# A change to a kernel

A Trainium2 kernel in raw Bass. Each change is traced through the code before it is run; then its result is given, and at the end why.

## The inputs

From the reference program:

~~~python
D_MODEL = 1024
BATCH = 1
SEQ = 256
DEPTH = 1
CONV_DIM = D_MODEL
CONV_WIDTH = 3
N_HEADS = 16
HEAD_DIM = 64
ATTN_DIM = N_HEADS * HEAD_DIM
MOBA_BLOCK = 256
TOP_BLOCKS = 3
Q_CHUNK = 32
ROPE_THETA = 10000.0
IN_PROJ_DIM = 3 * CONV_DIM + 3 * ATTN_DIM + 2 * D_MODEL
N_EXPERTS = 32
TOP_K = 4
D_FF = D_MODEL
SWIGLU_LIMIT = 7.0
SWIGLU_ALPHA = 1.702
MOE_BLOCK = 128
EPS = 1e-5
kernel_name = "hybrid_gated_conv_moba_moe_block"
_drawn_inputs = setup_inputs
def setup_inputs(seed: int = 0) -> dict:
    key = jax.random.key(seed)
    ks = jax.random.split(key, 16)
    f32 = jnp.float32
    nrm = lambda k, shape, fan_in: jax.random.normal(k, shape, f32) * (fan_in ** -0.5)
    return {
        "x": jax.random.normal(ks[0], (BATCH, SEQ, D_MODEL), f32),
        "norm_mix_g": 1.0 + 0.02 * jax.random.normal(ks[1], (D_MODEL,), f32),
        "w_in": nrm(ks[2], (D_MODEL, IN_PROJ_DIM), D_MODEL),
        "conv_w": nrm(ks[3], (CONV_WIDTH, CONV_DIM), CONV_WIDTH),
        "w_conv_out": nrm(ks[4], (CONV_DIM, D_MODEL), CONV_DIM),
        "w_attn_out": nrm(ks[5], (ATTN_DIM, D_MODEL), ATTN_DIM),
        "w_out": nrm(ks[6], (D_MODEL, D_MODEL), D_MODEL),
        "norm_ffn_g": 1.0 + 0.02 * jax.random.normal(ks[7], (D_MODEL,), f32),
        "router_w": nrm(ks[8], (D_MODEL, N_EXPERTS), D_MODEL),
        "router_b": 0.01 * jax.random.normal(ks[9], (N_EXPERTS,), f32),
        "w_gate_up": nrm(ks[10], (N_EXPERTS, D_MODEL, 2 * D_FF), D_MODEL),
        "b_gate_up": 0.02 * jax.random.normal(ks[11], (N_EXPERTS, 2 * D_FF), f32),
        "w_down": nrm(ks[12], (N_EXPERTS, D_FF, D_MODEL), D_FF),
        "b_down": 0.02 * jax.random.normal(ks[13], (N_EXPERTS, D_MODEL), f32),
        "norm_final_g": 1.0 + 0.02 * jax.random.normal(ks[14], (D_MODEL,), f32),
    }
def setup_inputs(seed=0):
    import zlib
    import numpy as np
    out = dict(_drawn_inputs(seed))
    spreads = {}
    factors = {'b_gate_up': 5.658, 'b_down': 6.434, 'norm_final_g': 2.879}
    for name, (base, spread) in spreads.items():
        noise = np.random.default_rng([zlib.crc32(name.encode()), seed]).standard_normal(out[name].shape)
        drawn = base * np.exp(spread * noise) if base else spread * noise
        out[name] = __import__('jax').numpy.asarray(drawn.astype(out[name].dtype))
    for name, factor in factors.items():
        out[name] = (out[name] * factor).astype(out[name].dtype)
    return out
~~~

## The kernel

This version passes the check below. Parts that the changes do not touch are left out, as marked.

~~~python
from contextlib import ExitStack
import numpy as np
import concourse.bass as bass
from concourse import mybir
F32 = mybir.dt.float32
F32R = mybir.dt.float32r
I32 = mybir.dt.int32
ALU = mybir.AluOpType
ACT = mybir.ActivationFunctionType
AX_X = mybir.AxisListType.X
P = 128
D = 1024
SEQ = 256
HEADS = 16
HEAD_DIM = 64
EXPERTS = 32
TOP_K = 4
D_FF = 1024
EPS = 1e-5
SWIGLU_LIMIT = 7.0
SWIGLU_ALPHA = 1.702
ROPE_THETA = 10000.0
SCALE = HEAD_DIM ** -0.5
KC = D // P
TT = SEQ // P
HALF = 512
PAIRS = HEADS // 2
COLS = 256
UNIT = KC * COLS
RING = 8
AHEAD = 2
SLOTS = 64
FIRST_SLOT = 0
PASSES = (FIRST_SLOT + SEQ + SLOTS - 1) // SLOTS
MASKED = -3.0e38
BUSY_START, BUSY_FEAT, BUSY_LAST, BUSY_STEP, BUSY_TOP, BUSY_SLOTS = 30, 8, 6, 3, 8, 4
ROUTE_STEPS = 2
GROUPS = [("q", 3 * D), ("k", 4 * D), ("v", 5 * D), ("conv_c", D), ("conv_x", 2 * D), ("conv_b", 0),
          ("gate_conv", 6 * D), ("gate_attn", 7 * D)]
PER_GROUP = D // COLS
IN_UNITS = [(g, i, c0 + i * COLS) for g, c0 in GROUPS for i in range(PER_GROUP)]
OUT_UNITS = [(g, i, i * COLS) for g in ("conv_out", "attn_out", "w_out") for i in range(PER_GROUP)]
MIX_UNITS = IN_UNITS + OUT_UNITS
N_MIX = len(MIX_UNITS)
ATTN_FROM = 3 * PER_GROUP
GU_UNITS = KC
DOWN_UNITS = KC // 2
EXPERT_UNITS = GU_UNITS + DOWN_UNITS
LATE = 6
OWN = 3
FIRST_EXPERTS = 3
PAD = -3.4e38
TAKEN = 3.4e38
BY_ACT = ("q", "k", "v", "conv_c", "gate_conv", "gate_attn")
TABLE = {}
# ... lines 56 to 60 left out
TABLE_COLS = _at
def constants():
    t = np.zeros((P, TABLE_COLS), np.float32)
    def put(name, a):
        lo, hi = TABLE[name]
        t[:, lo:hi] = a
# ... lines 67 to 71 left out
    half = HEAD_DIM // 2
# ... lines 73 to 78 left out
def build(nc, x, table, norm_mix_g, w_in, conv_w, w_conv_out, w_attn_out, w_out, norm_ffn_g, router_w,
          router_b, w_gate_up, b_gate_up, w_down, b_down, norm_final_g, out):
    with ExitStack() as ctx:
        def sb(name, shape, dt=F32):
            return ctx.enter_context(nc.sbuf_tensor(name, shape, dt))
        def sem(name):
            return ctx.enter_context(nc.semaphore(name))
        ring = sb("ring", [P, RING, UNIT])
        with ExitStack() as mixing:
            def early(name, shape):
                return mixing.enter_context(nc.sbuf_tensor(name, shape, F32R))
# ... lines 90 to 98 left out
        g_fin = sb("g_fin", [P, D])
        tab = sb("tab", [P, TABLE_COLS])
        h_tok = sb("h_tok", [P, TT, D])
        n_tok = sb("n_tok", [P, TT, D])
# ... lines 103 to 108 left out
        g_mix = sb("g_mix", [P, KC])
# ... lines 110 to 112 left out
        stat = sb("stat", [P, 8])
# ... lines 114 to 134 left out
        def tb(name, lo=0, n=None):
            a, b = TABLE[name]
            return tab[:, a + lo:(b if n is None else a + lo + n)]
# ... lines 138 to 146 left out
        n_feat = conv
        square = area_b[:, 0:D]
        def part(area, at, n):
            return area[:, at:at + n]
# ... lines 151 to 156 left out
        final = part(area_a, 0, TT * D).rearrange("p (t c) -> p t c", t=TT)
# ... lines 158 to 163 left out
        ps = ctx.enter_context(nc.psum_tensor("ps", [P, 8, HALF], F32))
        GATE, UP, Y0, Y1 = 0, 1, 2, 3
        ACT_T, SCAT_T, XG, XG_T = GATE, UP, Y0, Y1
        LOGITS, LOGITS_T, COUNTS, SPARE_BANK = 7, 0, 1, 6
        table_in = sem("table_in")
        x_in = [sem(f"x_in{t}") for t in range(TT)]
        gain_in = sem("gain_in")
        small_in = sem("small_in")
        bias_in = sem("bias_in")
        slot_in = [sem(f"slot_in{i}") for i in range(RING)]
        unit_used = sem("unit_used")
        taken_act = sem("taken_act")
        taken_dve = sem("taken_dve")
        hi_done = sem("hi_done")
        lo_dve = sem("lo_dve")
        lo_pool = sem("lo_pool")
        full_ready = sem("full_ready")
        a_hi_ready = sem("a_hi_ready")
        a_lo_ready = sem("a_lo_ready")
        a_lo_dve = sem("a_lo_dve")
        b_hi_ready = sem("b_hi_ready")
        b_lo_ready = sem("b_lo_ready")
        own_in = [sem(f"own_in{i}") for i in range(OWN)]
# ... lines 187 to 194 left out
        meaned = sem("meaned")
        rooted = sem("rooted")
        normed = sem("normed")
        flipped = sem("flipped")
        feat_ready = sem("feat_ready")
        roped = sem("roped")
        scored = sem("scored")
# ... lines 202 to 230 left out
        scattered = sem("scattered")
        summed = sem("summed")
        final_squared = sem("final_squared")
        final_meaned = sem("final_meaned")
        final_rooted = sem("final_rooted")
        final_step = sem("final_step")
        weighted = sem("weighted")
        final_ready = sem("final_ready")
        stored = sem("stored")
        block = ctx.enter_context(nc.Block())
        def wait_unit(eng, n):
            eng.wait_ge(slot_in[n % RING], 16 * (n // RING + 1))
        own = (area_d[:, 0:UNIT], q_feat[:].rearrange("p c s -> p (c s)"),
               area_c[:].rearrange("p c s -> p (c s)")[:, 0:UNIT])
        def ring_place(n):
            return ring[:, n % RING, :], slot_in[n % RING], 16 * (n // RING + 1)
        def own_place(i, loads):
            return own[i], own_in[i], 16 * loads
        def late_place(i, loads):
            return ring_late[:, i, :], late_in[i], 16 * loads
        BUFFERS = RING + OWN + LATE
        FIRST_PLACES = ([ring_place(N_MIX + i) for i in range(RING)] + [own_place(i, 1) for i in range(OWN)]
                        + [late_place(i, 1) for i in range(LATE)]
                        + [ring_place(N_MIX + RING + i) for i in range(RING)]
                        + [own_place(i, 2) for i in range(OWN)] + [late_place(i, 2) for i in range(LATE)]
                        + [ring_place(N_MIX + 2 * RING + i) for i in range(RING)])[:FIRST_EXPERTS * EXPERT_UNITS]
        def place(it, u):
            if isinstance(it, int) and it < FIRST_EXPERTS:
                return FIRST_PLACES[it * EXPERT_UNITS + u]
            buf, landed, value = FIRST_PLACES[(FIRST_EXPERTS - 1) * EXPERT_UNITS + u]
            return buf, landed, it * 16 + (value - 16 * (FIRST_EXPERTS - 1))
        def wait_expert_unit(eng, it, u):
            _, landed, value = place(it, u)
            eng.wait_ge(landed, value)
        def taken(n):
            by_act = MIX_UNITS[n][0] in BY_ACT
            count = sum((m[0] in BY_ACT) == by_act for m in MIX_UNITS[:n + 1])
            return (taken_act if by_act else taken_dve), count
        def expert_passes(eng, start, body, finish, begun=0, end=None):
            start(0)
            with eng.Fori(begun, EXPERTS) as e:
                body(0, e)
            finish(0)
            eng.wait_ge(route_step, ROUTE_STEPS)
            count = eng.value_load(most_i[0:1, 0:1], min_val=0, max_val=2 * SEQ)
            with eng.If(count > SLOTS):
                with eng.Fori(1, PASSES) as r:
                    start(r)
                    with eng.Fori(0, EXPERTS) as e:
                        body(r, e)
                    finish(r)
                if end is not None:
                    end()
        @block.sync
        def _(sp):
            mix_dram = {"conv_out": w_conv_out, "attn_out": w_attn_out, "w_out": w_out}
            def load_unit(n):
                name, _, c0 = MIX_UNITS[n]
                src = mix_dram.get(name, w_in)[:, c0:c0 + COLS].rearrange("(k p) n -> p k n", p=P)
                if n >= RING:
                    sp.wait_ge(lo_dve, n - RING + 1)
                    sp.wait_ge(lo_pool, n - RING + 1)
                sp.dma_start(ring[:, n % RING, :].rearrange("p (k n) -> p k n", k=KC), src).then_inc(
                    slot_in[n % RING], 16)
            for t in range(TT):
                sp.dma_start(h_tok[:, t, :], x[t * P:(t + 1) * P, :]).then_inc(x_in[t], 16)
            load_unit(0)
            sp.dma_start(tab[:], table).then_inc(table_in, 16)
            sp.dma_start(g_mix[:], norm_mix_g).then_inc(gain_in, 16)
            load_unit(1)
            sp.dma_start(taps[:], conv_w).then_inc(small_in, 16)
            sp.dma_start(r_w[:], router_w.rearrange("(k p) e -> p k e", p=P)).then_inc(small_in, 16)
            sp.dma_start(r_b[:], router_b.partition_broadcast(P)).then_inc(small_in, 16)
            sp.dma_start(g_ffn[:], norm_ffn_g.partition_broadcast(P)).then_inc(small_in, 16)
            for n in range(2, N_MIX):
                load_unit(n)
            def load_expert_unit(it, e, u):
                buf, landed, _ = place(it, u)
                if u < GU_UNITS:
                    src = w_gate_up[bass.ds(e, 1), u * P:(u + 1) * P, :].rearrange("e p n -> (e p) n")
                else:
                    src = w_down[bass.ds(e, 1), :, :].rearrange(
                        "e (h c p) n -> c p (e h) n", h=2, c=DOWN_UNITS)[u - GU_UNITS]
                    buf = buf.rearrange("p (h n) -> p h n", h=2)
                sp.dma_start(buf, src).then_inc(landed, 16)
            def start(r):
                if not isinstance(r, int):
                    return
                def load_first(i):
                    load_expert_unit(i // EXPERT_UNITS, i // EXPERT_UNITS, i % EXPERT_UNITS)
                sp.wait_ge(attn_taken, PAIRS)
                load_first(RING)
                sp.wait_ge(a_hi_ready, 5)
                sp.wait_ge(a_lo_ready, 3)
                load_first(RING + 1)
                for i in range(RING):
                    sp.wait_ge(lo_dve, N_MIX + i - RING + 1)
                    sp.wait_ge(lo_pool, N_MIX + i - RING + 1)
                    load_first(i)
                sp.wait_ge(b_hi_ready, 8)
                sp.wait_ge(b_lo_ready, 8)
                load_first(RING + 2)
                sp.wait_ge(unit_used, N_MIX)
                for i in range(RING + OWN, FIRST_EXPERTS * EXPERT_UNITS):
                    if i >= BUFFERS:
                        sp.wait_ge(unit_used, N_MIX + i - BUFFERS + 1)
                    load_first(i)
            def body(r, e):
                it = r * EXPERTS + e
                for u in range(EXPERT_UNITS):
                    sp.wait_ge(unit_used, it * EXPERT_UNITS + (N_MIX + u + 1 - EXPERT_UNITS))
                    load_expert_unit(it, e, u)
            def finish(r):
                for q in range(2 * TT):
                    t, n = q // 2, q % 2
                    cols = slice(n * HALF, (n + 1) * HALF)
                    sp.wait_ge(final_ready, r * (2 * TT) + (q + 1))
                    sp.dma_start(out[t * P:(t + 1) * P, cols], final[:, t, cols]).then_inc(stored, 16)
            def end():
                sp.wait_ge(stored, PASSES * 2 * TT * 16)
# ... lines 351 to 353 left out
        def _(pool):
            def lo_half(n):
                pool.wait_ge(hi_done, n + 1)
                pool.tensor_tensor(w_lo[:, n % AHEAD, UNIT // 2:], ring[:, n % RING, UNIT // 2:],
                                   w_hi[:, n % AHEAD, UNIT // 2:].bitcast(F32), ALU.subtract).then_inc(lo_pool, 1)
            pool.memset(weight_t[:], 0.0).then_inc(weight_zeroed, 1)
            pool.memset(area_a[:], 0.0).then_inc(zeroed, 1)
            pool.memset(area_c[:, :, 0:2], 0.0).then_inc(zeroed, 1)
            pool.memset(logit[:, :, EXPERTS:], PAD).then_inc(zeroed, 1)
            lo_half(0)
            for b in range(2):
                pool.wait_ge(a_hi_ready, b + 1)
                two = slice(2 * b, 2 * b + 2)
                pool.tensor_tensor(a_lo[:, two, :], n_feat[:, two, :], a_hi[:, two, :].bitcast(F32),
                                   ALU.subtract).then_inc(a_lo_ready, 1)
            lo_half(1)
            for n in range(N_MIX):
                name, i, _ = MIX_UNITS[n]
                if n == N_MIX - PER_GROUP:
                    pool.wait_ge(unit_used, n)
                    pool.memset(b_gu[:], 0.0).then_inc(bias_zeroed, 1)
                    pool.memset(b_dn[:], 0.0).then_inc(bias_zeroed, 1)
                    pool.wait_ge(bias_zeroed, 2)
                    pool.dma_start(b_gu[0:EXPERTS, :], b_gate_up).then_inc(bias_in, 16)
                    pool.dma_start(b_dn[0:EXPERTS, :], b_down).then_inc(bias_in, 16)
                    pool.dma_start(g_fin[:], norm_final_g.partition_broadcast(P)).then_inc(bias_in, 16)
                if n == N_MIX - 1:
                    pool.wait_ge(*taken(n - PER_GROUP))
                    pool.memset(y_sb[:, 0, :], 0.0).then_inc(y0_ready, 1)
                    pool.memset(y_sb[:, 1, :], 0.0).then_inc(y1_ready, 1)
                    pool.memset(scat_sb, 0.0).then_inc(scat_ready, 1)
                if n + AHEAD < N_MIX:
                    lo_half(n + AHEAD)
                if name == "conv_b":
                    pool.wait_ge(b_hi_ready, i + 1)
                    two = slice(2 * i, 2 * i + 2)
                    pool.tensor_tensor(b_lo[:, two, :], conv[:, two, :], b_hi[:, two, :].bitcast(F32),
                                       ALU.subtract).then_inc(b_lo_ready, 1)
                if n == len(IN_UNITS) - 1:
                    pool.wait_ge(a_hi_ready, 5)
                    pool.tensor_tensor(a_lo[:], q_feat[:], a_hi[:].bitcast(F32), ALU.subtract).then_inc(a_lo_ready, 1)
        @block.tensor
        def _(pe):
            def keep_busy(count, operand=tb("ident")):
                for _ in range(count):
                    pe.matmul(ps[:, SPARE_BANK, 0:P], operand, operand, start=True, stop=True)
            def flip(i):
                for c in range(2 * i, 2 * i + 2):
                    for t in range(TT):
                        at = (c % 2) * SEQ + t * P
                        mm = pe.transpose(ps[:, 2 + c // 2, at:at + P], n_tok[:, t, c * P:(c + 1) * P], tb("ident"))
                mm.then_inc(flipped, 1)
            def part_logits(i):
                pe.wait_ge(feat_ready, i + 1)
                for k in range(2 * i, 2 * i + 2):
                    rows = slice((k % 4) * EXPERTS, (k % 4 + 1) * EXPERTS)
                    mm = pe.matmul(ps[rows, LOGITS, 0:SEQ], r_w[:, k, :], n_feat[:, k, :], start=(k < 4),
                                   stop=(k >= 4), skip_group_check=True)
                return mm
            def project(n):
                name, i, _ = MIX_UNITS[n]
                bank = n % 2
                w_parts = [w[:, n % AHEAD, :].rearrange("p (k n) -> p k n", k=KC) for w in (w_hi, w_lo)]
                x_parts = (b_hi, b_lo) if name in ("conv_out", "w_out") else (a_hi, a_lo)
                pe.wait_ge(lo_dve, n + 1)
                pe.wait_ge(lo_pool, n + 1)
                if n >= 2:
                    pe.wait_ge(*taken(n - 2))
                for m in range(2):
                    for k in range(KC):
                        if name == "w_out" and i == 0 and m == 0 and k % 2 == 0:
                            pe.wait_ge(b_lo_ready, 5 + k // 2)
                        if n == 0 and m == 0 and k % 2 == 0:
                            pe.wait_ge(*((a_lo_ready, k // 2 + 1) if k < KC // 2 else (a_lo_dve, k // 2 - 1)))
                        for wp, xp in ((0, 0), (0, 1), (1, 0)):
                            w, src = w_parts[wp], x_parts[xp]
                            if name in ("v", "w_out"):
                                left_op, right_op = src[:, k, m * P:(m + 1) * P], w[:, k, :]
                            else:
                                left_op, right_op = w[:, k, m * P:(m + 1) * P], src[:, k, :]
                            mm = pe.matmul(ps[:, bank, m * COLS:(m + 1) * COLS], left_op, right_op,
                                           start=(k == 0 and wp + xp == 0), stop=(k == KC - 1 and wp == 1))
                mm.then_inc(unit_used, 1)
            def score(j):
                pe.wait_ge(roped, PER_GROUP + j // 2 + 1)
                if j >= 1:
                    pe.wait_ge(exp_done, j)
                pe.matmul(ps[:, 2, 0:SEQ].rearrange("p (h s) -> p h s", h=2), q_feat[:, j, 0:P],
                          k_feat[:, j, :, 0:P], start=True, stop=True)
                mm = pe.matmul(ps[:, 3, :].rearrange("p (h s) -> p h s", h=2), q_feat[:, j, P:SEQ],
                               k_feat[:, j, :, :], start=True, stop=True)
                mm.then_inc(scored, 1)
            def flip_prob(j):
                pe.wait_ge(prob_ready, j + 1)
                if j >= 1:
                    pe.wait_ge(prob_t_ready, j)
                for h in range(2):
                    for b in range(3):
                        mm = pe.transpose(ps[:, 4 + h, b * P:(b + 1) * P], prob[:, h, b * P:(b + 1) * P],
                                          tb("ident"))
                mm.then_inc(prob_flipped, 1)
            def attend(j):
                pe.wait_ge(prob_t_ready, j + 1)
                if j == 0:
                    pe.wait_ge(*taken(ATTN_FROM - 1))
                else:
                    pe.wait_ge(attn_taken, j)
                for kt in range(2):
                    for h in range(2):
                        v = n_tok[:, kt, j * P + h * HEAD_DIM:j * P + (h + 1) * HEAD_DIM]
                        lo = kt * P
                        mm = pe.matmul(ps[h * HEAD_DIM:(h + 1) * HEAD_DIM, 6, lo:SEQ], v,
                                       prob_t[:, h, 2 * lo:2 * lo + SEQ - lo], start=(kt == 0), stop=(kt == 1),
                                       skip_group_check=True)
                mm.then_inc(attended, 1)
            pe.wait_ge(weight_zeroed, 1)
            keep_busy(BUSY_START, weight_t[:, 0:P])
            pe.wait_ge(table_in, 16)
            pe.wait_ge(normed, 1)
            for i in range(4):
                flip(i)
            keep_busy(BUSY_FEAT)
            for n in range(N_MIX):
                if MIX_UNITS[n][0] == "attn_out" and MIX_UNITS[n][1] == 0:
                    pe.wait_ge(a_lo_ready, 3)
                if MIX_UNITS[n][0] == "conv_out" and MIX_UNITS[n][1] == 0:
                    pe.wait_ge(b_lo_ready, 4)
                project(n)
                if n == N_MIX - 1:
# ... lines 483 to 493 left out
                    flip_prob(s - 1)
                if 2 <= s < PAIRS + 2:
                    attend(s - 2)
            keep_busy(BUSY_LAST)
            part_logits(2)
            pe.wait_ge(hg_ready, 4)
            flip(3)
# ... lines 501 to 518 left out
            def flip_weights():
                pe.wait_ge(weighted, 1)
                for t in range(TT):
                    mm = pe.transpose(ps[0:EXPERTS, XG, t * P:(t + 1) * P], weight[:, t, :], tb("ident"))
                    if t == 0:
                        mm.then_inc(scat_flipped, 1)
                mm.then_inc(routed, 1)
            def start_result():
                pe.wait_ge(logit_step, 3)
                for t in range(TT):
                    for n in range(2):
                        pe.matmul(ps[:, 4 + 2 * t + n, :], weight_t[:, t * P:(t + 1) * P],
                                  b_dn[:, n * HALF:(n + 1) * HALF], start=True, stop=True)
            def gather(g, busy):
                pe.wait_ge(onehot_ready, g)
                pe.wait_ge(y0_ready, busy)
                for t in range(TT):
                    for n in range(2):
                        mm = pe.matmul(ps[n * SLOTS:(n + 1) * SLOTS, XG, :], onehot[:, t, :],
                                       n_tok[:, t, n * HALF:(n + 1) * HALF], start=(t == 0), stop=(t == TT - 1),
                                       skip_group_check=True)
                mm.then_inc(gathered, 1)
            def flip_gathered(g, busy):
                if isinstance(g, int) and g == 1:
                    keep_busy(BUSY_STEP)
                pe.wait_ge(xg_ready, g)
                pe.wait_ge(y1_ready, busy)
                for c in range(4):
                    mm = pe.transpose(ps[:, XG_T, c * P:(c + 1) * P], xg_sb[:, c * P:(c + 1) * P], tb("ident"))
                mm.then_inc(xg_flipped, 1)
            def scatter(t, n, restart=False):
                return pe.matmul(ps[:, 4 + 2 * t + n, :], scat_sb[:, t, :], y_sb[:, n, :],
                                 start=restart, stop=True, skip_group_check=True)
# ... lines 552 to 619 left out
            def scatter_waits(n):
                pe.wait_ge(y0_ready, n)
                pe.wait_ge(y1_ready, n)
                pe.wait_ge(scat_ready, n)
            def finish(r):
                scatter_waits((r + 1) * EXPERTS + 1)
                for t in range(TT):
                    for n in range(2):
                        scatter(t, n).then_inc(scattered, 1)
            expert_passes(pe, start, body, finish, begun=FIRST_EXPERTS - 1)
        @block.scalar
        def _(act):
            def load_root_table():
                act.wait_ge(ones_ready, 1)
                act.activation(spare[:, 1:2], spare[:, 0:1], ACT.Sqrt)
            def squares(t):
                act.activation(square, h_tok[:, t, :], ACT.Square,
                               accum_out=stat[:, t:t + 1]).then_inc(squared, 1)
            def hi(n):
                wait_unit(act, n)
                if n >= AHEAD:
                    act.wait_ge(unit_used, n - AHEAD + 1)
                act.copy(w_hi[:, n % AHEAD, :], ring[:, n % RING, :]).then_inc(hi_done, 1)
            def root(n):
                act.wait_ge(meaned, n)
                act.activation(stat[:, 4:4 + TT], stat[:, 2:2 + TT], ACT.Sqrt).then_inc(rooted, 1)
# ... lines 646 to 676 left out
            def take_prob_t(j):
                act.wait_ge(prob_flipped, j + 1)
                if j >= 1:
                    act.wait_ge(attended, j)
                act.copy(prob_t, ps[:, 4:6, 0:3 * P]).then_inc(prob_t_ready, 1)
            load_root_table()
            act.wait_ge(x_in[0], 16)
            squares(0)
            root(1)
            hi(0)
            for b in range(4):
                act.wait_ge(full_ready, b + 1)
                act.copy(a_hi[:, 2 * b:2 * b + 2, :], n_feat[:, 2 * b:2 * b + 2, :]).then_inc(a_hi_ready, 1)
            hi(1)
            for n in range(N_MIX):
                name, i, _ = MIX_UNITS[n]
# ... lines 693 to 700 left out
                if n == len(IN_UNITS) - 1:
                    act.wait_ge(attn_taken, PAIRS)
                    act.copy(a_hi[:], q_feat[:]).then_inc(a_hi_ready, 1)
                    load_root_table()
                if name == "attn_out":
                    act.wait_ge(*taken(n))
                    act.copy(b_hi[:, two, :], merged[:, two, :]).then_inc(b_hi_ready, 1)
                if name == "w_out" and i >= 1:
                    act.wait_ge(flipped, 4 + i)
                    act.copy(n_feat[:, 2 * i - 2:2 * i, :].rearrange("p c s -> p (c s)"),
                             ps[:, 1 + i, :]).then_inc(feat_ready, 1)
                if name == "w_out":
# ... lines 713 to 754 left out
            def finish(r):
                load_root_table()
                for t in range(TT):
                    for n in range(2):
                        act.wait_ge(summed, r * (2 * TT) + (2 * t + n + 1))
                        cols = slice(n * HALF, (n + 1) * HALF)
                        act.activation(final[:, t, cols], h_tok[:, t, cols], ACT.Square,
                                       accum_out=half_sum[:, t, n:n + 1]).then_inc(final_squared, 1)
                    act.wait_ge(final_meaned, r * TT + (t + 1))
                    act.activation(stat[:, 4 + t:5 + t], stat[:, 2 + t:3 + t], ACT.Sqrt).then_inc(final_rooted, 1)
            expert_passes(act, start, body, finish)
        @block.vector
        def _(dve):
            done = [0]
            def link(ins):
                done[0] += 1
                ins.then_inc(dve_done, 1)
                dve.wait_ge(dve_done, done[0])
            def mean(src):
                dve.tensor_scalar(stat[:, 2:2 + TT], src, 1.0 / D, EPS, ALU.mult, ALU.add).then_inc(meaned, 1)
            def lo_half(n):
                dve.wait_ge(hi_done, n + 1)
                dve.tensor_tensor(w_lo[:, n % AHEAD, 0:UNIT // 2], ring[:, n % RING, 0:UNIT // 2],
                                  w_hi[:, n % AHEAD, 0:UNIT // 2].bitcast(F32), ALU.subtract).then_inc(lo_dve, 1)
            def inv_root(n, to):
                dve.wait_ge(rooted, n)
                link(dve.reciprocal(to, stat[:, 4:4 + TT]))
            def pairs(n):
                return ps[:, n % 2, :].rearrange("p (m s) -> p m s", m=2)
# ... lines 784 to 843 left out
            def normalise(j):
                dve.wait_ge(exp_done, j + 1)
                link(dve.reciprocal(row_inv[:], row_sum[:]))
                for q in range(2):
                    for h in range(2):
                        i = 2 * q + h
                        lo, hi = (0, P) if q == 0 else (P, 3 * P)
                        last = dve.tensor_scalar(prob[:, h, lo:hi], prob[:, h, lo:hi], row_inv[:, i:i + 1], None,
                                                 ALU.mult)
                last.then_inc(prob_ready, 1)
            def take_attn(j):
                dve.wait_ge(attended, j + 1)
                dve.tensor_copy(q_feat[:, j, :], ps[:, 6, 0:SEQ]).then_inc(attn_taken, 1)
# ... lines 857 to 866 left out
            last.then_inc(normed, 1)
            lo_half(0)
            dve.wait_ge(gain_in, 16)
            dve.wait_ge(flipped, 4)
            for c in range(KC):
                last = dve.tensor_scalar(n_feat[:, c, :], ps[:, 2 + c // 2, (c % 2) * SEQ:(c % 2 + 1) * SEQ],
                                         g_mix[:, c:c + 1], None, ALU.mult)
                if c % 2:
                    last.then_inc(full_ready, 1)
            for b in range(2, 4):
                dve.wait_ge(a_hi_ready, b + 1)
                two = slice(2 * b, 2 * b + 2)
                dve.tensor_tensor(a_lo[:, two, :], n_feat[:, two, :], a_hi[:, two, :].bitcast(F32),
                                  ALU.subtract).then_inc(a_lo_dve, 1)
            lo_half(1)
            dve.wait_ge(zeroed, 2)
            dve.wait_ge(small_in, 16 * 4)
            for n in range(N_MIX):
                name, i, _ = MIX_UNITS[n]
                s = n - ATTN_FROM
# ... lines 887 to 902 left out
                if name == "attn_out":
                    two = slice(2 * i, 2 * i + 2)
                    dve.wait_ge(b_hi_ready, 5 + i)
                    dve.tensor_tensor(b_lo[:, two, :], merged[:, two, :], b_hi[:, two, :].bitcast(F32),
                                      ALU.subtract).then_inc(b_lo_ready, 1)
                if 0 <= s < PAIRS:
                    normalise(s)
                if 2 <= s < PAIRS + 2:
                    take_attn(s - 2)
            dve.wait_ge(flipped, 8)
            dve.wait_ge(feat_ready, 3)
            dve.tensor_copy(n_feat[:, KC - 2:, :].rearrange("p c s -> p (c s)"), ps[:, 5, :]).then_inc(feat_ready, 1)
            dve.wait_ge(squared, 1 + TT * PER_GROUP)
            link(dve.tensor_reduce(stat[:, 0:TT], part_sum[:], AX_X, ALU.add))
# ... lines 917 to 941 left out
            def count_most():
                dve.wait_ge(routed, 4)
                link(dve.tensor_reduce(most[:], ps[:, LOGITS, 0:EXPERTS], AX_X, ALU.max))
                dve.tensor_scalar(most_i[:], most[:], float(FIRST_SLOT), None, ALU.add).then_inc(route_step, 1)
                dve.wait_ge(route_step, ROUTE_STEPS)
            def weigh():
                shape = [P, TT, EXPERTS]
                dve.wait_ge(logit_step, 2)
                link(dve.tensor_tensor(weight[:], weight[:], chosen[:], ALU.mult))
                link(dve.tensor_reduce(top[:], weight[:], AX_X, ALU.add))
                link(dve.reciprocal(first[:], top[:]))
                dve.tensor_tensor(weight[:], weight[:], first[:].unsqueeze(2).to_broadcast(shape),
                                  ALU.mult).then_inc(weighted, 1)
                dve.wait_ge(weighted, 1)
            def next_tokens(e):
                for t in range(TT):
                    last = dve.tensor_scalar(onehot[:, t, :], tb("slot", 0, SLOTS), slot_of[:, t, bass.ds(e, 1)],
                                             inv_h[:, t:t + 1], ALU.is_equal, ALU.mult)
                last.then_inc(onehot_ready, 1)
            def pick_bias(e):
                dve.tensor_copy(pick, tab[:, bass.ds(e + TABLE["ident"][0], 1)].to_broadcast([P, SLOTS])).then_inc(
                    pick_ready, 1)
# ... lines 964 to 976 left out
            def body(r, e):
# ... lines 978 to 993 left out
                dve.scalar_tensor_tensor(out=up_sb, in0=up_sb, scalar=1.0, in1=gate_sb, op0=ALU.add,
                                         op1=ALU.mult).then_inc(up_ready, 1)
                dve.wait_ge(up_ready, it * 2 + 2)
                dve.wait_ge(sig_ready, it + 1)
                dve.tensor_tensor(act_sb, up_sb, sig_sb, ALU.mult).then_inc(act_ready, 1)
                dve.wait_ge(unit_used, it * EXPERT_UNITS + (N_MIX + EXPERT_UNITS))
                dve.tensor_copy(y_sb[:, 1, :], ps[:, Y1, :]).then_inc(y1_ready, 1)
            def finish(r):
                def add(t):
                    for n in range(2):
                        cols = slice(n * HALF, (n + 1) * HALF)
                        dve.wait_ge(scattered, r * (2 * TT) + (2 * t + n + 1))
                        dve.tensor_tensor(h_tok[:, t, cols], h_tok[:, t, cols], ps[:, 4 + 2 * t + n, :],
                                          ALU.add).then_inc(summed, 1)
                def final_mean(t):
                    dve.wait_ge(final_squared, r * (2 * TT) + 2 * (t + 1))
                    dve.tensor_tensor(stat[:, t:t + 1], half_sum[:, t, 0:1], half_sum[:, t, 1:2],
                                      ALU.add).then_inc(final_step, 1)
                    dve.wait_ge(final_step, r * (2 * TT) + (2 * t + 1))
                    dve.tensor_scalar(stat[:, 2 + t:3 + t], stat[:, t:t + 1], 1.0 / D, EPS, ALU.mult,
                                      ALU.add).then_inc(final_meaned, 1)
                def final_norm(t):
                    dve.wait_ge(final_rooted, r * TT + (t + 1))
                    dve.reciprocal(stat[:, 6 + t:7 + t], stat[:, 4 + t:5 + t]).then_inc(final_step, 1)
                    dve.wait_ge(final_step, r * (2 * TT) + (2 * t + 2))
                    for n in range(2):
                        cols = slice(n * HALF, (n + 1) * HALF)
                        dve.scalar_tensor_tensor(out=final[:, t, cols], in0=h_tok[:, t, cols],
                                                 scalar=stat[:, 6 + t:7 + t], in1=g_fin[:, cols], op0=ALU.mult,
                                                 op1=ALU.mult).then_inc(final_ready, 1)
                for t in range(TT):
                    add(t)
                dve.wait_ge(summed, (r + 1) * (2 * TT))
                for t in range(TT):
                    final_mean(t)
                    final_norm(t)
            expert_passes(dve, start, body, finish)
def kernel(**inputs):
    import concourse.bacc as bacc
    from concourse.bass_utils import run_bass_kernel_spmd
    a = {n: np.ascontiguousarray(v) for n, v in inputs.items()}
    arrays = {
        "x": a["x"].reshape(SEQ, D),
        "table": constants(),
        "norm_mix_g": np.ascontiguousarray(a["norm_mix_g"].reshape(KC, P).T),
        "w_in": a["w_in"],
        "conv_w": np.ascontiguousarray(a["conv_w"].reshape(3, KC, P).transpose(2, 1, 0)),
        "w_conv_out": a["w_conv_out"],
        "w_attn_out": a["w_attn_out"],
        "w_out": a["w_out"],
        "norm_ffn_g": a["norm_ffn_g"],
        "router_w": a["router_w"],
        "router_b": a["router_b"],
        "w_gate_up": a["w_gate_up"],
        "b_gate_up": a["b_gate_up"],
        "w_down": a["w_down"],
        "b_down": a["b_down"],
        "norm_final_g": a["norm_final_g"],
    }
    nc = bacc.Bacc("TRN2", target_bir_lowering=False, num_devices=1)
    args = [nc.dram_tensor(f"in_{n}", v.shape, mybir.dt.from_np(v.dtype), kind="ExternalInput").ap()
            for n, v in arrays.items()]
    args.append(nc.dram_tensor("out_hidden", (SEQ, D), F32, kind="ExternalOutput").ap())
    build(nc, *args)
    r = run_bass_kernel_spmd(nc, [{f"in_{n}": v for n, v in arrays.items()}], core_ids=[0])
    return r.results[0]["out_hidden"].reshape(1, SEQ, D)
~~~

## The check

Each version is built for the chip and then run in the instruction-level simulator with its race detector on. The run must end, and the outputs must be finite and agree with the reference within bounds. A version can fail by a data race, a semaphore race, a deadlock, NaN or inf, wrong values, a read of memory that it has not written, or a refusal by the build. The simulator fills memory that was never written with NaN and refuses most reads of bytes that still belong to an earlier tile.

## Change 1, to the kernel above

~~~diff
--- before.py
+++ after.py
@@ -30,10 +30,10 @@
 RING = 8
 AHEAD = 2
 SLOTS = 64
-FIRST_SLOT = 0
+FIRST_SLOT = 40
 PASSES = (FIRST_SLOT + SEQ + SLOTS - 1) // SLOTS
 MASKED = -3.0e38
-BUSY_START, BUSY_FEAT, BUSY_LAST, BUSY_STEP, BUSY_TOP, BUSY_SLOTS = 30, 8, 6, 3, 8, 4
+BUSY_START, BUSY_LAST, BUSY_STEP, BUSY_TOP, BUSY_SLOTS = 30, 6, 3, 8, 4
 ROUTE_STEPS = 2
 GROUPS = [("q", 3 * D), ("k", 4 * D), ("v", 5 * D), ("conv_c", D), ("conv_x", 2 * D), ("conv_b", 0),
           ("gate_conv", 6 * D), ("gate_attn", 7 * D)]
@@ -47,8 +47,9 @@
 DOWN_UNITS = KC // 2
 EXPERT_UNITS = GU_UNITS + DOWN_UNITS
 LATE = 6
+LATE_ORDER = (0, 2, 1, 3, 4, 5)
 OWN = 3
-FIRST_EXPERTS = 3
+FIRST_EXPERTS = 4
 PAD = -3.4e38
 TAKEN = 3.4e38
 BY_ACT = ("q", "k", "v", "conv_c", "gate_conv", "gate_attn")
@@ -165,6 +166,7 @@
         GATE, UP, Y0, Y1 = 0, 1, 2, 3
         ACT_T, SCAT_T, XG, XG_T = GATE, UP, Y0, Y1
         LOGITS, LOGITS_T, COUNTS, SPARE_BANK = 7, 0, 1, 6
+        ident_in = sem("ident_in")
         table_in = sem("table_in")
         x_in = [sem(f"x_in{t}") for t in range(TT)]
         gain_in = sem("gain_in")
@@ -177,10 +179,10 @@
         hi_done = sem("hi_done")
         lo_dve = sem("lo_dve")
         lo_pool = sem("lo_pool")
-        full_ready = sem("full_ready")
+        hi_first = sem("hi_first")
         a_hi_ready = sem("a_hi_ready")
+        x_lo_ready = sem("x_lo_ready")
         a_lo_ready = sem("a_lo_ready")
-        a_lo_dve = sem("a_lo_dve")
         b_hi_ready = sem("b_hi_ready")
         b_lo_ready = sem("b_lo_ready")
         own_in = [sem(f"own_in{i}") for i in range(OWN)]
@@ -195,6 +197,7 @@
         meaned = sem("meaned")
         rooted = sem("rooted")
         normed = sem("normed")
+        x_flipped = sem("x_flipped")
         flipped = sem("flipped")
         feat_ready = sem("feat_ready")
         roped = sem("roped")
@@ -233,6 +236,7 @@
         final_squared = sem("final_squared")
         final_meaned = sem("final_meaned")
         final_rooted = sem("final_rooted")
+        final_summed = sem("final_summed")
         final_step = sem("final_step")
         weighted = sem("weighted")
         final_ready = sem("final_ready")
@@ -249,11 +253,14 @@
         def late_place(i, loads):
             return ring_late[:, i, :], late_in[i], 16 * loads
         BUFFERS = RING + OWN + LATE
-        FIRST_PLACES = ([ring_place(N_MIX + i) for i in range(RING)] + [own_place(i, 1) for i in range(OWN)]
-                        + [late_place(i, 1) for i in range(LATE)]
-                        + [ring_place(N_MIX + RING + i) for i in range(RING)]
-                        + [own_place(i, 2) for i in range(OWN)] + [late_place(i, 2) for i in range(LATE)]
-                        + [ring_place(N_MIX + 2 * RING + i) for i in range(RING)])[:FIRST_EXPERTS * EXPERT_UNITS]
+        def first_place(i):
+            turn, at = divmod(i, BUFFERS)
+            if at < RING:
+                return ring_place(N_MIX + turn * RING + at)
+            if at < RING + OWN:
+                return own_place(at - RING, turn + 1)
+            return late_place(LATE_ORDER[at - RING - OWN], turn + 1)
+        FIRST_PLACES = [first_place(i) for i in range(FIRST_EXPERTS * EXPERT_UNITS)]
         def place(it, u):
             if isinstance(it, int) and it < FIRST_EXPERTS:
                 return FIRST_PLACES[it * EXPERT_UNITS + u]
@@ -294,9 +301,10 @@
                     slot_in[n % RING], 16)
             for t in range(TT):
                 sp.dma_start(h_tok[:, t, :], x[t * P:(t + 1) * P, :]).then_inc(x_in[t], 16)
+            sp.dma_start(tb("ident"), table[:, 0:P]).then_inc(ident_in, 16)
+            sp.dma_start(g_mix[:], norm_mix_g).then_inc(gain_in, 16)
             load_unit(0)
-            sp.dma_start(tab[:], table).then_inc(table_in, 16)
-            sp.dma_start(g_mix[:], norm_mix_g).then_inc(gain_in, 16)
+            sp.dma_start(tab[:, P:], table[:, P:]).then_inc(table_in, 16)
             load_unit(1)
             sp.dma_start(taps[:], conv_w).then_inc(small_in, 16)
             sp.dma_start(r_w[:], router_w.rearrange("(k p) e -> p k e", p=P)).then_inc(small_in, 16)
@@ -320,8 +328,8 @@
                     load_expert_unit(i // EXPERT_UNITS, i // EXPERT_UNITS, i % EXPERT_UNITS)
                 sp.wait_ge(attn_taken, PAIRS)
                 load_first(RING)
-                sp.wait_ge(a_hi_ready, 5)
-                sp.wait_ge(a_lo_ready, 3)
+                sp.wait_ge(a_hi_ready, KC + 1)
+                sp.wait_ge(a_lo_ready, 1)
                 load_first(RING + 1)
                 for i in range(RING):
                     sp.wait_ge(lo_dve, N_MIX + i - RING + 1)
@@ -330,8 +338,9 @@
                 sp.wait_ge(b_hi_ready, 8)
                 sp.wait_ge(b_lo_ready, 8)
                 load_first(RING + 2)
-                sp.wait_ge(unit_used, N_MIX)
                 for i in range(RING + OWN, FIRST_EXPERTS * EXPERT_UNITS):
+                    if i < BUFFERS:
+                        sp.wait_ge(unit_used, N_MIX - 1 if i < RING + OWN + 2 else N_MIX)
                     if i >= BUFFERS:
                         sp.wait_ge(unit_used, N_MIX + i - BUFFERS + 1)
                     load_first(i)
@@ -361,11 +370,6 @@
             pool.memset(area_c[:, :, 0:2], 0.0).then_inc(zeroed, 1)
             pool.memset(logit[:, :, EXPERTS:], PAD).then_inc(zeroed, 1)
             lo_half(0)
-            for b in range(2):
-                pool.wait_ge(a_hi_ready, b + 1)
-                two = slice(2 * b, 2 * b + 2)
-                pool.tensor_tensor(a_lo[:, two, :], n_feat[:, two, :], a_hi[:, two, :].bitcast(F32),
-                                   ALU.subtract).then_inc(a_lo_ready, 1)
             lo_half(1)
             for n in range(N_MIX):
                 name, i, _ = MIX_UNITS[n]
@@ -390,13 +394,17 @@
                     pool.tensor_tensor(b_lo[:, two, :], conv[:, two, :], b_hi[:, two, :].bitcast(F32),
                                        ALU.subtract).then_inc(b_lo_ready, 1)
                 if n == len(IN_UNITS) - 1:
-                    pool.wait_ge(a_hi_ready, 5)
+                    pool.wait_ge(a_hi_ready, KC + 1)
                     pool.tensor_tensor(a_lo[:], q_feat[:], a_hi[:].bitcast(F32), ALU.subtract).then_inc(a_lo_ready, 1)
         @block.tensor
         def _(pe):
             def keep_busy(count, operand=tb("ident")):
                 for _ in range(count):
                     pe.matmul(ps[:, SPARE_BANK, 0:P], operand, operand, start=True, stop=True)
+            def flip_x(c):
+                for t in range(TT):
+                    mm = pe.transpose(ps[:, c, t * P:(t + 1) * P], n_tok[:, t, c * P:(c + 1) * P], tb("ident"))
+                mm.then_inc(x_flipped, 1)
             def flip(i):
                 for c in range(2 * i, 2 * i + 2):
                     for t in range(TT):
@@ -416,15 +424,18 @@
                 w_parts = [w[:, n % AHEAD, :].rearrange("p (k n) -> p k n", k=KC) for w in (w_hi, w_lo)]
                 x_parts = (b_hi, b_lo) if name in ("conv_out", "w_out") else (a_hi, a_lo)
                 pe.wait_ge(lo_dve, n + 1)
-                pe.wait_ge(lo_pool, n + 1)
+                if n >= 1:
+                    pe.wait_ge(lo_pool, n + 1)
                 if n >= 2:
                     pe.wait_ge(*taken(n - 2))
-                for m in range(2):
-                    for k in range(KC):
-                        if name == "w_out" and i == 0 and m == 0 and k % 2 == 0:
-                            pe.wait_ge(b_lo_ready, 5 + k // 2)
-                        if n == 0 and m == 0 and k % 2 == 0:
-                            pe.wait_ge(*((a_lo_ready, k // 2 + 1) if k < KC // 2 else (a_lo_dve, k // 2 - 1)))
+                for k in range(KC):
+                    if name == "w_out" and i == 0 and k % 2 == 0:
+                        pe.wait_ge(b_lo_ready, 5 + k // 2)
+                    if n == 0:
+                        pe.wait_ge(x_lo_ready, k + 1)
+                        if k == KC // 2:
+                            pe.wait_ge(lo_pool, 1)
+                    for m in range(2):
                         for wp, xp in ((0, 0), (0, 1), (1, 0)):
                             w, src = w_parts[wp], x_parts[xp]
                             if name in ("v", "w_out"):
@@ -432,7 +443,8 @@
                             else:
                                 left_op, right_op = w[:, k, m * P:(m + 1) * P], src[:, k, :]
                             mm = pe.matmul(ps[:, bank, m * COLS:(m + 1) * COLS], left_op, right_op,
-                                           start=(k == 0 and wp + xp == 0), stop=(k == KC - 1 and wp == 1))
+                                           start=(k + m + wp + xp == 0), stop=(k == KC - 1 and wp == 1),
+                                           skip_group_check=True)
                 mm.then_inc(unit_used, 1)
             def score(j):
                 pe.wait_ge(roped, PER_GROUP + j // 2 + 1)
@@ -468,14 +480,13 @@
                 mm.then_inc(attended, 1)
             pe.wait_ge(weight_zeroed, 1)
             keep_busy(BUSY_START, weight_t[:, 0:P])
-            pe.wait_ge(table_in, 16)
+            pe.wait_ge(ident_in, 16)
             pe.wait_ge(normed, 1)
-            for i in range(4):
-                flip(i)
-            keep_busy(BUSY_FEAT)
+            for c in range(KC):
+                flip_x(c)
             for n in range(N_MIX):
                 if MIX_UNITS[n][0] == "attn_out" and MIX_UNITS[n][1] == 0:
-                    pe.wait_ge(a_lo_ready, 3)
+                    pe.wait_ge(a_lo_ready, 1)
                 if MIX_UNITS[n][0] == "conv_out" and MIX_UNITS[n][1] == 0:
                     pe.wait_ge(b_lo_ready, 4)
                 project(n)
@@ -494,6 +505,7 @@
                     flip_prob(s - 1)
                 if 2 <= s < PAIRS + 2:
                     attend(s - 2)
+            pe.wait_ge(table_in, 16)
             keep_busy(BUSY_LAST)
             part_logits(2)
             pe.wait_ge(hg_ready, 4)
@@ -683,10 +695,15 @@
             act.wait_ge(x_in[0], 16)
             squares(0)
             root(1)
-            hi(0)
-            for b in range(4):
-                act.wait_ge(full_ready, b + 1)
-                act.copy(a_hi[:, 2 * b:2 * b + 2, :], n_feat[:, 2 * b:2 * b + 2, :]).then_inc(a_hi_ready, 1)
+            act.wait_ge(gain_in, 16)
+            for half in range(2):
+                wait_unit(act, 0)
+                cols = slice(half * (UNIT // 2), (half + 1) * (UNIT // 2))
+                act.copy(w_hi[:, 0, cols], ring[:, 0, cols]).then_inc(hi_first if half == 0 else hi_done, 1)
+                for c in range(half * (KC // 2), (half + 1) * (KC // 2)):
+                    act.wait_ge(x_flipped, c + 1)
+                    act.activation(a_hi[:, c, :], ps[:, c, 0:SEQ], ACT.Copy,
+                                   scale=g_mix[:, c:c + 1]).then_inc(a_hi_ready, 1)
             hi(1)
             for n in range(N_MIX):
                 name, i, _ = MIX_UNITS[n]
@@ -706,7 +723,7 @@
                     act.wait_ge(*taken(n))
                     act.copy(b_hi[:, two, :], merged[:, two, :]).then_inc(b_hi_ready, 1)
                 if name == "w_out" and i >= 1:
-                    act.wait_ge(flipped, 4 + i)
+                    act.wait_ge(flipped, i)
                     act.copy(n_feat[:, 2 * i - 2:2 * i, :].rearrange("p c s -> p (c s)"),
                              ps[:, 1 + i, :]).then_inc(feat_ready, 1)
                 if name == "w_out":
@@ -773,7 +790,7 @@
             def mean(src):
                 dve.tensor_scalar(stat[:, 2:2 + TT], src, 1.0 / D, EPS, ALU.mult, ALU.add).then_inc(meaned, 1)
             def lo_half(n):
-                dve.wait_ge(hi_done, n + 1)
+                dve.wait_ge(*((hi_first, 1) if n == 0 else (hi_done, n + 1)))
                 dve.tensor_tensor(w_lo[:, n % AHEAD, 0:UNIT // 2], ring[:, n % RING, 0:UNIT // 2],
                                   w_hi[:, n % AHEAD, 0:UNIT // 2].bitcast(F32), ALU.subtract).then_inc(lo_dve, 1)
             def inv_root(n, to):
@@ -867,19 +884,14 @@
             last.then_inc(normed, 1)
             lo_half(0)
             dve.wait_ge(gain_in, 16)
-            dve.wait_ge(flipped, 4)
             for c in range(KC):
-                last = dve.tensor_scalar(n_feat[:, c, :], ps[:, 2 + c // 2, (c % 2) * SEQ:(c % 2 + 1) * SEQ],
-                                         g_mix[:, c:c + 1], None, ALU.mult)
-                if c % 2:
-                    last.then_inc(full_ready, 1)
-            for b in range(2, 4):
-                dve.wait_ge(a_hi_ready, b + 1)
-                two = slice(2 * b, 2 * b + 2)
-                dve.tensor_tensor(a_lo[:, two, :], n_feat[:, two, :], a_hi[:, two, :].bitcast(F32),
-                                  ALU.subtract).then_inc(a_lo_dve, 1)
+                dve.wait_ge(a_hi_ready, c + 1)
+                dve.scalar_tensor_tensor(out=a_lo[:, c, :], in0=ps[:, c, 0:SEQ], scalar=g_mix[:, c:c + 1],
+                                         in1=a_hi[:, c, :].bitcast(F32), op0=ALU.mult,
+                                         op1=ALU.subtract).then_inc(x_lo_ready, 1)
             lo_half(1)
             dve.wait_ge(zeroed, 2)
+            dve.wait_ge(table_in, 16)
             dve.wait_ge(small_in, 16 * 4)
             for n in range(N_MIX):
                 name, i, _ = MIX_UNITS[n]
@@ -909,7 +921,7 @@
                     normalise(s)
                 if 2 <= s < PAIRS + 2:
                     take_attn(s - 2)
-            dve.wait_ge(flipped, 8)
+            dve.wait_ge(flipped, 4)
             dve.wait_ge(feat_ready, 3)
             dve.tensor_copy(n_feat[:, KC - 2:, :].rearrange("p c s -> p (c s)"), ps[:, 5, :]).then_inc(feat_ready, 1)
             dve.wait_ge(squared, 1 + TT * PER_GROUP)
@@ -999,34 +1011,40 @@
                 dve.wait_ge(unit_used, it * EXPERT_UNITS + (N_MIX + EXPERT_UNITS))
                 dve.tensor_copy(y_sb[:, 1, :], ps[:, Y1, :]).then_inc(y1_ready, 1)
             def finish(r):
-                def add(t):
-                    for n in range(2):
-                        cols = slice(n * HALF, (n + 1) * HALF)
-                        dve.wait_ge(scattered, r * (2 * TT) + (2 * t + n + 1))
-                        dve.tensor_tensor(h_tok[:, t, cols], h_tok[:, t, cols], ps[:, 4 + 2 * t + n, :],
-                                          ALU.add).then_inc(summed, 1)
+                def add(t, n):
+                    cols = slice(n * HALF, (n + 1) * HALF)
+                    dve.wait_ge(scattered, r * (2 * TT) + (2 * t + n + 1))
+                    dve.tensor_tensor(h_tok[:, t, cols], h_tok[:, t, cols], ps[:, 4 + 2 * t + n, :],
+                                      ALU.add).then_inc(summed, 1)
                 def final_mean(t):
                     dve.wait_ge(final_squared, r * (2 * TT) + 2 * (t + 1))
                     dve.tensor_tensor(stat[:, t:t + 1], half_sum[:, t, 0:1], half_sum[:, t, 1:2],
-                                      ALU.add).then_inc(final_step, 1)
-                    dve.wait_ge(final_step, r * (2 * TT) + (2 * t + 1))
+                                      ALU.add).then_inc(final_summed, 1)
+                    dve.wait_ge(final_summed, r * TT + (t + 1))
                     dve.tensor_scalar(stat[:, 2 + t:3 + t], stat[:, t:t + 1], 1.0 / D, EPS, ALU.mult,
                                       ALU.add).then_inc(final_meaned, 1)
-                def final_norm(t):
+                def final_root(t):
                     dve.wait_ge(final_rooted, r * TT + (t + 1))
                     dve.reciprocal(stat[:, 6 + t:7 + t], stat[:, 4 + t:5 + t]).then_inc(final_step, 1)
-                    dve.wait_ge(final_step, r * (2 * TT) + (2 * t + 2))
-                    for n in range(2):
-                        cols = slice(n * HALF, (n + 1) * HALF)
-                        dve.scalar_tensor_tensor(out=final[:, t, cols], in0=h_tok[:, t, cols],
-                                                 scalar=stat[:, 6 + t:7 + t], in1=g_fin[:, cols], op0=ALU.mult,
-                                                 op1=ALU.mult).then_inc(final_ready, 1)
-                for t in range(TT):
-                    add(t)
+                    dve.wait_ge(final_step, r * TT + (t + 1))
+                def final_norm(t, n):
+                    cols = slice(n * HALF, (n + 1) * HALF)
+                    dve.scalar_tensor_tensor(out=final[:, t, cols], in0=h_tok[:, t, cols],
+                                             scalar=stat[:, 6 + t:7 + t], in1=g_fin[:, cols], op0=ALU.mult,
+                                             op1=ALU.mult).then_inc(final_ready, 1)
+                add(0, 0)
+                add(0, 1)
+                add(1, 0)
+                final_mean(0)
+                add(1, 1)
                 dve.wait_ge(summed, (r + 1) * (2 * TT))
-                for t in range(TT):
-                    final_mean(t)
-                    final_norm(t)
+                final_root(0)
+                final_norm(0, 0)
+                final_mean(1)
+                final_norm(0, 1)
+                final_root(1)
+                final_norm(1, 0)
+                final_norm(1, 1)
             expert_passes(dve, start, body, finish)
 def kernel(**inputs):
     import concourse.bacc as bacc
~~~

### Trace

1. Hunks in order.
- Constants: `FIRST_SLOT` 0 to 40, so `PASSES` = 359 // 64 = 5. `BUSY_FEAT` goes, `LATE_ORDER` is new, `FIRST_EXPERTS` 3 to 4.
- Semaphores: `ident_in`, `hi_first`, `x_lo_ready`, `x_flipped`, `final_summed` added. `full_ready`, `a_lo_dve` removed.
- `first_place` rebuilds `FIRST_PLACES` over ring, own and late buffers.
- SP: table split at column P, order of first DMAs, waits on `a_hi_ready`, `a_lo_ready`, `unit_used`.
- Pool: first `a_lo` work removed; one wait becomes `KC + 1`.
- PE: `flip_x` into banks 0..7; `project` has k outermost, one `start` per bank; ident and table waits.
- ACT: `w_hi` unit 0 in halves, `a_hi` from PSUM with `scale=g_mix`; `flipped` wait renumbered.
- DVE: `lo_half(0)` waits `hi_first`; `a_lo` from PSUM; `table_in` wait; `flipped` 4; `finish` reordered.

2. Does the split table leave bytes unwritten? `tb("ident")` receives `table[:, 0:P]`, and `tab[:, P:]` the rest. This needs ident at columns 0..127; the `TABLE` offsets are left out. PE waits `ident_in` 16 before `flip_x`. DVE waits `table_in` before its mixing loop, and PE before `BUSY_LAST`. DVE's later read of ident in `pick_bias` follows `a_hi_ready`, which follows `x_flipped`, which follows `ident_in`. Printed readers are covered.

3. Start-up PSUM. `flip_x(c)` writes bank c, columns 0..255. ACT waits `x_flipped` c+1 and reads bank c; DVE waits `a_hi_ready` c+1 and reads it next. For c=0: PE may be in bank 1, ACT in bank 1 only after PE finished it, DVE in bank 0. For c=7 the same holds. Two engines never share a bank there. `project(0)` writes bank 0 after `x_lo_ready` 1, when both readers have left. `project(1)` writes bank 1 after `project(0)` waited for `x_lo_ready` 8. Bank 6 held only `keep_busy` output from the same engine. Banks 2 and 3 for `score` come later still.

4. Is the new arithmetic legal? ACT reads PSUM and writes SBUF with a [P,1] scale; the Trainium skill's ScalarE page gives func(scale*in + bias) and allows pointer scales. `g_mix` is landed by `act.wait_ge(gain_in, 16)`. DVE takes one tensor from PSUM and one from SBUF, within the one-PSUM-input rule. `a_lo` = x*g - `a_hi`, the residue of the rounded value. The full `n_feat` copy is not formed, and its later writes (`feat_ready`) belong to the second norm.

5. Unit 0 weights. `hi_first` follows columns 0..1023 (k 0..3) and DVE reads exactly these. `hi_done` 1 follows columns 1024..2047, Pool's half. PE: `lo_dve` 1 covers k 0..3, `lo_pool` 1 is waited at k=4, before the first read of k 4. For n=1 both are waited at 2. The SP reload of slot 0 at n=8 waits `lo_dve` 1 and `lo_pool` 1, behind both ACT reads. No gap.

6. Does one start suffice for two column groups? First matmul k=m=wp=xp=0 clears the bank's bits over all four quadrants, then writes columns 0..255. The m=1 matmul at k=0 has no start; bits of columns 256..511 are clear, so it overwrites and sets them. Its next two add. At k=7 both groups only add. The PSUM page names this idiom for disjoint columns. `w_out` i=0 waits `b_lo_ready` 5,6,7,8 at k=0,2,4,6 before either m reads that chunk. Values hold.

7. Circular wait at start? DVE `normed`, then `lo_half(0)` needs `hi_first`; ACT needs only `gain_in` and `slot_in[0]` for it. ACT chunks need PE flips, which need `normed` and `ident_in`, already reachable. PE flips wait for no consumer. SP issues the ident, gain and unit 0 without waiting. Pool's `lo_half(1)` waits `hi_done` 2 from `hi(1)`, which is behind nothing of Pool. It unwinds.

8. Renumbered counters. `a_hi_ready`: eight chunks, then `q_feat` makes 9 = `KC + 1`. `a_lo_ready`: only Pool's one increment, waited at 1. `flipped`: the late flips are four, so ACT waits 1,2,3 (was 5,6,7) and DVE 4 (was 8). The left-out lines may hold other waits; none is guessed at.

9. Expert places, N_MIX 44, BUFFERS 17. Expert 3 has units 36..47, turn 2, at 2..13: ring indices 62..67 (slots 6,7,0,1,2,3, values 128,128,144,144,144,144), own 0..2 at 48, late 0,2,1 at 48. Twelve different buffers. For it=4 the value is +16, one more load each. SP's body wait at it=4, u=0: 48+44+1-12 = 81, meaning unit 36 consumed: right buffer. For first loads i=17: `unit_used` 45, unit 0 consumed. At it=159 the formula is unchanged.

10. Do the early late-buffer loads trample the last unit? i=11,12 go to late 0 and 2 after `unit_used` 43, while unit 43 uses `w_hi[:,1]`, `w_lo[:,1]`, `b_hi`, `b_lo`. The order (0,2) fits slot 0 of `w_hi` and of `w_lo`, each one UNIT, if those are allocated first. That allocation is left out, so this stays the place with least printed support. Units 42's operands are finished at 43.

11. Later passes. Mean load is 256*4/32 = 32, so the largest load exceeds 24 and `count > SLOTS` holds: passes 1..4 run. Capacity 320 covers 40+256 slots. `most_i` is at most 296, within 512. `stored` ends at 5*4*16, matching `end`. Is `final` rewritten while an earlier store still reads it? The `start` code of the compute engines is left out; printed lines do not decide it. The `slot_of` offset is likewise left out.

12. `finish`, r=0. DVE adds three quarters (`summed` 3), then `final_mean(0)` waits `final_squared` 2; ACT had `summed` 1 and 2, so it arrives. ACT then waits `final_meaned` 1, roots, squares t=1 after `summed` 3 and 4. `add(1,1)` gives 4 without needing ACT beyond `final_squared` 2. `final_root(0)` waits `final_rooted` 1, `final_step` 1. `final_norm(0,0)` overwrites the squares of t=0, finished before that root. `final_mean(1)` waits squared 4, summed 2; root 2, step 2. `final_ready` goes (0,0),(0,1),(1,0),(1,1), as SP's q expects. For r=1 counters begin at 4, 2, 2 and the same pattern closes. The link stat-to-scalar is guarded by `final_step` waits. A longer chain does not appear.

13. Weighing: no printed line fails. The riskiest new access is the load of late 0 and 2 over freed weights, closed by `unit_used` N_MIX - 1 subject to the unseen layout; next is the spill path now exercised. The new PSUM sharing closes with `x_lo_ready`. The forecast is a pass, with the remaining doubt on those left-out lines.

Verdict before the run: it passes the check (chance of passing: 79 in 100).

### Result

The version passed the check.

## Why change 1 passed

A near version failed with a data race:

~~~text
PsumBankConflict: PSUM bank conflict (core 0): DVE READ(ps) and the earlier Activation READ(ps) both use PSUM bank 2, partitions 0-31, and nothing orders them: the earlier instruction is Activation instruction #6 and engine DVE is only synchronized with Activation instructions through #5.
Prior Instruction I-3809 : ACT Activation wait:S[flipped]>=1 out=[dt.float32r@a_hi_set+256:[[2048, 128], [1, 256]]] in=[dt.float32@ps_set+1280:[[4096, 128], [1, 256]], 0, dt.float32@g_mix_set+1:[[8, 128], [1, 1]], 0] func=ActivationFunctionType.Copy  update:S[a_hi_ready]++1
[cut]
~~~

From that version to this one (the hunks that bear on the fault; 3 others are left out):

~~~diff
--- before.py
+++ after.py
@@ -198,4 +198,5 @@
         rooted = sem("rooted")
         normed = sem("normed")
+        x_flipped = sem("x_flipped")
         flipped = sem("flipped")
         feat_ready = sem("feat_ready")
@@ -242,6 +243,4 @@
         stored = sem("stored")
         block = ctx.enter_context(nc.Block())
-        def x_flipped(c):
-            return ps[:, 2 + c // 2, (c % 2) * SEQ:(c % 2 + 1) * SEQ]
         def wait_unit(eng, n):
             eng.wait_ge(slot_in[n % RING], 16 * (n // RING + 1))
@@ -403,4 +402,8 @@
                 for _ in range(count):
                     pe.matmul(ps[:, SPARE_BANK, 0:P], operand, operand, start=True, stop=True)
+            def flip_x(c):
+                for t in range(TT):
+                    mm = pe.transpose(ps[:, c, t * P:(t + 1) * P], n_tok[:, t, c * P:(c + 1) * P], tb("ident"))
+                mm.then_inc(x_flipped, 1)
             def flip(i):
                 for c in range(2 * i, 2 * i + 2):
@@ -441,5 +444,5 @@
                                 left_op, right_op = w[:, k, m * P:(m + 1) * P], src[:, k, :]
                             mm = pe.matmul(ps[:, bank, m * COLS:(m + 1) * COLS], left_op, right_op,
-                                           start=(k == 0 and wp + xp == 0), stop=(k == KC - 1 and wp == 1),
+                                           start=(k + m + wp + xp == 0), stop=(k == KC - 1 and wp == 1),
                                            skip_group_check=True)
                 mm.then_inc(unit_used, 1)
@@ -480,7 +483,6 @@
             pe.wait_ge(ident_in, 16)
             pe.wait_ge(normed, 1)
-            for i in range(4):
-                flip(i)
-            keep_busy(BUSY_FEAT)
+            for c in range(KC):
+                flip_x(c)
             for n in range(N_MIX):
                 if MIX_UNITS[n][0] == "attn_out" and MIX_UNITS[n][1] == 0:
@@ -700,6 +702,6 @@
                 act.copy(w_hi[:, 0, cols], ring[:, 0, cols]).then_inc(hi_first if half == 0 else hi_done, 1)
                 for c in range(half * (KC // 2), (half + 1) * (KC // 2)):
-                    act.wait_ge(flipped, c // 2 + 1)
-                    act.activation(a_hi[:, c, :], x_flipped(c), ACT.Copy,
+                    act.wait_ge(x_flipped, c + 1)
+                    act.activation(a_hi[:, c, :], ps[:, c, 0:SEQ], ACT.Copy,
                                    scale=g_mix[:, c:c + 1]).then_inc(a_hi_ready, 1)
             hi(1)
@@ -885,5 +887,5 @@
             for c in range(KC):
                 dve.wait_ge(a_hi_ready, c + 1)
-                dve.scalar_tensor_tensor(out=a_lo[:, c, :], in0=x_flipped(c), scalar=g_mix[:, c:c + 1],
+                dve.scalar_tensor_tensor(out=a_lo[:, c, :], in0=ps[:, c, 0:SEQ], scalar=g_mix[:, c:c + 1],
                                          in1=a_hi[:, c, :].bitcast(F32), op0=ALU.mult,
                                          op1=ALU.subtract).then_inc(x_lo_ready, 1)
~~~

The riskiest spot is two readers of one transposed chunk. ACT reads chunk c from PSUM, and DVE reads it after `dve.wait_ge(a_hi_ready, c + 1)` while ACT goes on to chunk c+1. Here `flip_x` puts each chunk in its own bank, and both engines read `ps[:, c, 0:SEQ]`, so the overlap falls on different banks.

The near version read `ps[:, 2 + c // 2, ...]`. The ACT instruction in the message reads `ps_set+1280`, which is 2*512 + 256, so it is chunk 1 in bank 2. It raises `a_hi_ready` to 2. The DVE read is cut; likely it is chunk 0, released at `a_hi_ready` 1, which matches "through #5". The PSUM page and the message agree on the rule: two engines on one bank and quadrant must be ordered, reads included.

The near version also kept `start=(k == 0 and wp + xp == 0)` with k outermost. By the PSUM page, the start at m=1 clears the bits of m=0, so k=1 would overwrite the k=0 sum of m=0 (not run). `start=(k + m + wp + xp == 0)` leaves one clear per bank.

On a chip. No chip run of this version is shown, and a pass in the simulator leaves that open.

The trace in hindsight. The forecast was right. Step 3 decided it: one bank per chunk, with DVE one chunk behind ACT. Step 6 closed the second risk with the PSUM page's rule.

Step 7 is false in "ACT needs only `gain_in` and `slot_in[0]` for it": ahead of that copy ACT also waits `ones_ready`, `x_in[0]` and, in `root(1)`, `meaned` 1. The same step is false in that `hi(1)` "is behind nothing of Pool": it follows ACT's chunk reads, which wait for PE's flips, and PE first waits `weight_zeroed` 1 from Pool. That increment is on Pool's first memset, ahead of its `lo_half` calls, so it closes no cycle. The printed part shows no cycle through any of these waits, and the run ended.

The counts of steps 8, 9, 11 and 12 recount correctly: 9, 81, 45, 320 and 5*4*16. Steps 2, 10 and 11 rested on left-out table offsets, the late-buffer layout and the compute engines' `start`; for this run the pass settles those doubts.

To carry over. When a second engine starts reading PSUM chunks one step behind the first, check that neighbouring chunks lie in different banks, not merely different columns. When loops over accumulation groups in one bank are interchanged, recheck which matmul carries `start`.
